# A change to a kernel

A Trainium2 kernel in raw Bass. Each change is traced through the code before it is run; then its result is given, and at the end why.

## The inputs

From the reference program:

~~~python
D_MODEL = 1024
BATCH = 1
SEQ = 1024
DEPTH = 1
D_MIX = D_MODEL
SSM_WIDTH = D_MIX // 2
SSM_GROUP = 16
SSM_GROUPS = SSM_WIDTH // SSM_GROUP
SSM_STATE = 64
MLA_HEADS = 4
QK_NOPE = 128
QK_ROPE = 64
QK_DIM = QK_NOPE + QK_ROPE
V_HEAD = 128
MLA_WIDTH = MLA_HEADS * V_HEAD
Q_LORA = 256
KV_LORA = 128
PLE_DIM = 256
ROPE_THETA = 10000.0
Q_BLOCK = 128
LN_EPS = 1e-5
RMS_EPS = 1e-6
DT_MIN = 1e-3
DT_MAX = 1e-1
MAX_POS_OFFSET = 4096
DEEPNORM_ALPHA = (2 * DEPTH) ** 0.25
DEEPNORM_BETA = (8 * DEPTH) ** -0.25
IN_SPLITS = (SSM_WIDTH, SSM_WIDTH, Q_LORA, KV_LORA, QK_ROPE, MLA_WIDTH)
D_IN = sum(IN_SPLITS)
IN_SPLIT_POINTS = tuple(int(v) for v in np.cumsum(IN_SPLITS)[:-1])
GRID_W = 64
HEAD_DIM = 64
N_HEADS_DIL = 8
N_HEADS_NA = 8
WIDTH_DIL = N_HEADS_DIL * HEAD_DIM
WIDTH_NA = N_HEADS_NA * HEAD_DIM
DIL_PATTERNS = ((128, 1), (512, 4), (2048, 16))
QUERY_BLOCK = 64
NA_ROWS_MAX = 8
NA_COLS = 16
T5_BUCKETS = 32
T5_MAX_DISTANCE = 1024
D_FF = 2816
CONV_WIDTH = 3
def setup_inputs(seed=0):
    out = dict(first_inputs(seed))
    for name, value in second_inputs(seed + 1).items():
        if name != "x":
            out[name + "_2"] = value
    return out
def setup_inputs(seed=0):
    import zlib
    import numpy as np
    out = dict(_drawn_inputs(seed))
    spreads = {}
    factors = {'a_re': 64.0,
     'a_im': 64.0,
     'log_dt': 64.0,
     'b_re': 64.0,
     'b_im': 64.0,
     'c_re': 64.0,
     'c_im': 64.0,
     'b_glu': 8.0,
     'q_norm_g': 8.0,
     'kv_norm_g': 8.0,
     'g_mix_2': 8.0,
     'g_ffn_2': 3.758,
     'conv_b_2': 8.0,
     'g_final_2': 2.704}
    for name, (base, spread) in spreads.items():
        noise = np.random.default_rng([zlib.crc32(name.encode()), seed]).standard_normal(out[name].shape)
        drawn = base * np.exp(spread * noise) if base else spread * noise
        out[name] = __import__('jax').numpy.asarray(drawn.astype(out[name].dtype))
    for name, factor in factors.items():
        out[name] = (out[name] * factor).astype(out[name].dtype)
    return out
~~~

## The kernel

This version passes the check below. Parts that the changes do not touch are left out, as marked.

~~~python
import math
from contextlib import ExitStack
import numpy as np
import concourse.bass as bass
from concourse import mybir
F32 = mybir.dt.float32
I32 = mybir.dt.int32
F32R = mybir.dt.float32r
ALU = mybir.AluOpType
ACT = mybir.ActivationFunctionType
P = 128
SEQ = 1024
D = 1024
FT = D // P
BANK = 512
# ... lines 16 to 24 left out
CHUNKS = SEQ // STEP
# ... lines 26 to 37 left out
for _name, _n in (("ln_emb_g", 8), ("ln_emb_b", 8), ("b_glu", 4), ("q_norm_g", 2), ("kv_norm_g", 1),
                  ("ln_g", 8), ("ln_b", 8), ("c", 8), ("b_ada", 48), ("g_mix", 8), ("g_ffn", 8),
                  ("conv_w", 3 * 2 * N_UP), ("conv_b", 2 * N_UP), ("g_final", 8)):
# ... lines 41 to 53 stand in the diff
        def cols(a, b, parts=P):
            if b <= FRONT * PAGE:
                return front[0:parts, a:b]
            return back[0:parts, a - FRONT * PAGE:b - FRONT * PAGE]
        def rounded_pages(name, a, n):
            return [nc.alloc_sbuf_tensor_at(f"{name}_{k}", [P, PAGE], F32R, offset=pages_at + at * PAGE * 4)[:, :]
                    for k, at in enumerate(range(a, a + n) if isinstance(a, int) else a)]
# ... lines 61 to 63 left out
        def page(a, n=1, off=0):
            return cols(a * PAGE + off, (a + n) * PAGE + off)
        def pages(a, n):
            return page(a, n).rearrange("p (k t) -> p k t", k=n)
        def two(b):
            return ps[:, b:b + 2, :].rearrange("p a b -> p (a b)")
# ... lines 70 to 90 left out
        ring = pages(0, RING)
        XN = pages(4, FT)
        XS = pages(12, 4)
        SS = page(12, 4).rearrange("p (i q n) -> p i q n", i=2, q=PAIRS)
        YF = pages(12, 4)
        GS = pages(16, 4)
        WB = page(20, 4).rearrange("p (i q n) -> p i q n", i=2, q=PAIRS)
        CQ = pages(20, 2)
# ... lines 99 to 101 left out
        GM = pages(24, 4)
# ... lines 103 to 108 left out
        _e0 = 40 * PAGE + 2 * PAIRS * 144
        EE = cols(_e0, _e0 + 2 * PAIRS * CHUNKS).rearrange("p (i q n) -> p i q n", i=2, q=PAIRS)
# ... lines 111 to 125 stand in the diff
        V2 = page(24, 4).rearrange("p (k d) -> p k d", k=8)
        OAT = pages(28, 4)
        DQ, DK, DVT = pages(28, 4), pages(24, 4), pages(38, 4)
# ... lines 129 to 132 left out
        QN2, ONT = pages(12, 4), pages(16, 4)
# ... lines 134 to 139 left out
        VTR = pages(16, 4)
        MRG, GT = pages(20, FT), pages(38, 2)
        U2_G, P1_G, U3_G, S2_G = (cols(40 * PAGE + BANK * k, 40 * PAGE + BANK * (k + 1)) for k in range(4))
        ACTV, UPB, UPC = pages(20, 6), pages(38, 2), pages(18, 2)
# ... lines 144 to 148 left out
        HV, HV2, H4 = pages(24, FT), pages(20, FT), pages(16, 4)
        X3, X4 = pages(12, FT), pages(4, FT)
        H_ALL = [nc.alloc_sbuf_tensor_at(n, [P, FT * PAGE], F32R, offset=pages_at + a * PAGE * 4)[:, :]
                 .rearrange("p (k t) -> p k t", k=FT) for n, a in (("h_high", 4), ("h_low", 42))]
        HH, HL = ([x[:, k, :] for k in range(FT)] for x in H_ALL)
# ... lines 154 to 162 stand in the diff
            m = (b - B_WPG) // 2
            if m == 2:
# ... lines 165 to 169 left out
        GATE_FIRST = rounded_pages("gate_first", 20, 2)
        AR = rounded_pages("ffn_parts", (32, 33, 40, 41, 12, 13, 14, 15), 8)
        WR_UP = rounded_pages("up_parts", (16, 17, 34, 36, 35, 37), 6)
# ... lines 173 to 185 left out
        WR_OUT = rounded_pages("out_parts", (34, 36, 35, 37, 32, 33), 6)
# ... lines 187 to 229 left out
        def attention_pe(pe, A, bufs, items, per_turn, turns, before):
# ... lines 231 to 276 left out
        def attention_dve(dve, A, bufs, items, per_turn, turns, scale, before):
            SBUF, PTB = bufs
            n, step, used = len(items), 0, 0
            for what in steps_of(items, per_turn, turns):
# ... lines 281 to 306 left out
                if 0 <= j < n:
# ... lines 308 to 314 left out
                    dve.tensor_copy(PTB[j % 2][:, 0:h], two(4)[:, 0:h]).then_inc(S(f"{A}_pt_dve"), 1)
# ... lines 316 to 322 left out
        def attention_act(act, A, bufs, items, scale):
            SBUF, PTB = bufs
            n = len(items)
            for i in range(n + LAG):
# ... lines 327 to 335 left out
                if 0 <= j < n:
                    w = items[j][2]
                    if w > P:
# ... lines 339 to 342 left out
                        act.activation(PTB[j % 2][:, BANK:BANK + h], two(4)[:, BANK:BANK + h], ACT.Copy)\
# ... lines 344 to 347 left out
        BUFS_1 = ([page(20), page(22), page(21)], [page(47), page(23)])
        PT_IN = [BUFS_1[0][2], BUFS_1[0][0]]
        BUFS_2 = ([page(32), page(33), page(34)], [page(35), page(36)])
        def mla_items():
            items = []
            for h in range(MLA_HEADS):
# ... lines 354 to 364 stand in the diff
            turns = [(OBUF[h % 2], GM[:, h, :], GM[:, h, :]) for h in range(MLA_HEADS)]
            return items, 8, turns
# ... lines 367 to 374 left out
        def dl_pe(pe):
            for u in range(DL_UNITS + DL_OUT):
                if u < DL_UNITS:
# ... lines 378 to 381 left out
                    for i in range(2):
                        h = slice(64 * i, 64 * i + 64)
# ... lines 384 to 456 left out
        def dl_act(act):
            for u in range(DL_UNITS + DL_OUT):
# ... lines 459 to 473 left out
                if o >= 0 and o % 4 == 3:
                    hp, half = divmod(o // 4, 2)
# ... lines 476 to 496 left out
        def na_pe(pe):
            for u in range(NA_UNITS + OUT_LAG):
                if u < NA_UNITS:
                    hp, m, c0, n = na_unit(u)
# ... lines 501 to 520 left out
                if 0 <= o < NA_UNITS:
                    hp, m, c0, n = na_unit(o)
# ... lines 523 to 533 left out
        def na_dve(dve):
            for u in range(NA_UNITS + OUT_LAG):
                if u < NA_UNITS:
                    hp, m, c0, n = na_unit(u)
# ... lines 538 to 561 left out
        def na_act(act):
            for u in range(NA_UNITS + OUT_LAG):
# ... lines 564 to 583 left out
                if o >= 0 and o % 4 == 3:
                    hp, half = divmod(o // 4, 2)
# ... lines 586 to 610 left out
        def tiles_to(N, k):
            names = list(NORMS)
            return sum(NORMS[x] for x in names[:names.index(N)]) + k
# ... lines 614 to 630 left out
        def norm_pe(pe, N, kts, src, ones_, centered, T, ready=None, parts=FT):
            if centered:
# ... lines 633 to 637 left out
                spread_tiles(pe, T[2][:, 0:256]).then_inc(S("norm_mean_spread"), 1)
            for k in range(kts):
                pe.wait_ge(S("norm_square"), tiles_to(N, k + 1))
                sum_tiles(pe, 2, ones_, T[k % 2], k == 0, k == kts - 1).then_inc(S("norm_square_used"), 1)
            pe.wait_ge(S("norm_rstd"), norms_to(N))
            spread_tiles(pe, T[2][:, 256:512]).then_inc(S("norm_spread"), 1)
# ... lines 644 to 649 left out
        def square_act(act, N, k, src, T):
# ... lines 651 to 654 left out
            act.activation(T[k % 2], src(k), ACT.Square).then_inc(S("norm_square"), 1)
        def square_dve(dve, N, k, T):
# ... lines 657 to 661 left out
            dve.tensor_tensor(T[2], T[0] if k == 1 else T[2], T[k % 2], ALU.add).then_inc(S("tile_added"), 1)
        def sum_pe(pe, N, T):
            pe.wait_ge(S("tile_added"), added_to(N, ADDED[N] - 1))
            sum_tiles(pe, 0, ones[:], T[2], True, False)
            for k in range(ADDED[N], FT):
                pe.wait_ge(S("norm_square"), squares_to(N, k + 1))
                sum_tiles(pe, 0, ones[:], T[k % 2], False, k == FT - 1).then_inc(S("norm_square_used"), 1)
            pe.wait_ge(S("norm_rstd"), norms_to(N))
            spread_tiles(pe, T[2][:, 256:512]).then_inc(S("norm_spread"), 1)
# ... lines 671 to 716 left out
        def final_scale_dve(dve, h, k):
            dve.wait_ge(S("norm_spread"), norms_to("final") + h)
            x = half_of(X4[:, k, :], h).rearrange("p (j t) -> p j t", j=2)
            dve.scalar_tensor_tensor(x, x, V("g_final", k), FINAL_SPREAD[h], ALU.mult, ALU.mult)\
                .then_inc(S("norm_ready"), 1)
# ... lines 722 to 725 left out
        def squares_act(act, N, kts, src, epscol, centered, T):
            for k in range(kts):
                if centered:
                    act.wait_ge(S("norm_centred"), centred_to(N, k + 1))
                if k >= 2:
                    act.wait_ge(S("norm_square_used"), tiles_to(N, k - 1))
                act.activation(T[k % 2], src(k), ACT.Square).then_inc(S("norm_square"), 1)
            act.wait_ge(S("norm_square_used"), tiles_to(N, kts))
            act.activation(T[2][:, 256:512], ps[:, 2, 0:256], ACT.Sqrt, bias=eps[:, epscol:epscol + 1])\
                .then_inc(S("norm_std"), 1)
        def norm_act(act, N, kts, src, dst, gain, bias, epscol, centered, T):
            squares_act(act, N, kts, src, epscol, centered, T)
            for k in range(kts):
                act.wait_ge(S("norm_scaled"), tiles_to(N, k + 1))
                if bias is None:
                    act.activation(dst(k), dst(k), ACT.Copy, scale=gain(k)).then_inc(S("norm_ready"), 1)
                else:
                    act.activation(dst(k), dst(k), ACT.Identity, scale=gain(k), bias=bias(k))\
                        .then_inc(S("norm_ready"), 1)
# ... lines 745 to 748 left out
        def rstd_dve(dve, N, kts, src, centered, T, between=None):
            if centered:
                dve.wait_ge(S("norm_mean"), centred_to(N, FT) // FT)
                dve.tensor_copy(T[2][:, 0:256], ps[:, 0, 0:256]).then_inc(S("norm_stat_read"), 1)
# ... lines 753 to 759 left out
            dve.reciprocal(T[2][:, 256:512], T[2][:, 256:512]).then_inc(S("norm_rstd"), 1)
# ... lines 761 to 779 left out
        def latent_sums_pe(pe, i):
            pe.wait_ge(S("norm_square"), tiles_to("kv_norm", i + 1))
            ones_ = ones_q if i else ones_kv
            sum_tiles(pe, 7, ones_[:], TEMPS_2[i % 2], i < 2, i != 1).then_inc(S("norm_square_used"), 1)
        def latent_spread_pe(pe, N):
            pe.wait_ge(S("norm_rstd"), norms_to(N))
            if N == "q_norm":
                pe.wait_ge(S("norm_scaled"), tiles_to("kv_norm", 1))
            else:
                pe.wait_ge(S("z_free"), 16)
# ... lines 790 to 793 left out
        def latent_square_act(act, i):
            if i == 2:
                act.wait_ge(S("norm_square_used"), tiles_to("kv_norm", 1))
            act.activation(TEMPS_2[i % 2], latent(i)[0], ACT.Square).then_inc(S("norm_square"), 1)
        def latent_root_act(act, N, i):
            act.wait_ge(S("norm_square_used"), tiles_to("kv_norm", i + 1))
# ... lines 800 to 802 left out
        def latent_gain_act(act, i):
            x, _, gain = latent(i)
            act.wait_ge(S("norm_scaled"), tiles_to("kv_norm", i + 1))
            act.activation(x, x, ACT.Copy, scale=gain).then_inc(S("norm_ready"), 1)
# ... lines 807 to 915 left out
        def _(sp):
# ... lines 917 to 938 left out
            def slot_free(b):
# ... lines 940 to 942 left out
                if KINDS[o - B_WOUT] == "summed":
                    X = UP if o >= B_UP else OUT if o >= B_WOUT2 else GATES
                    n, half = divmod(o - X.base, 2)
# ... lines 946 to 995 left out
            def gates_out(n):
                sp.wait_ge(S("block_act"), GATES.act["s", 2 * n + 1] if n < FIRST else GATES.act["v", n])
                for half in range(2):
                    sp.dma_start(gate_spill[2 * n + half], GT[:, half, :]).then_inc(S("gates_out"), 16)
# ... lines 1000 to 1042 left out
            for h in range(2):
                for k in range(FT):
                    sp.wait_ge(S("norm_ready"), tiles_to("final", 8 * h + k + 1))
# ... lines 1046 to 1054 left out
        def _(pool):
# ... lines 1056 to 1088 left out
            pool.wait_ge(S("norm_ready"), tiles_to("q_norm", 2))
            for half in range(2):
                pool.dma_start(page(46)[64 * half:64 * half + 64, :], KR[0:64, :]).then_inc(S("kr_landed"), 16)
                pool.dma_start(page(47)[64 * half:64 * half + 64, :], KR[64:128, :]).then_inc(S("kr_landed"), 16)
            pool.wait_ge(S("dve_step"), DVE_STEP["cm_zero"])
            pool.dma_start(CM[:, SEQ - P:SEQ], t["causal"]).then_inc(S("cm_landed"), 16)
# ... lines 1095 to 1103 left out
            for k in range(4):
                pool.tensor_tensor(MH[k], GS[:, k, :], zero[:, 0:1].to_broadcast((P, PAGE)), ALU.add)\
                    .then_inc(S("pool_step"), 1)
                pool.wait_ge(S("pool_step"), POOL_STEP["zero"] + k + 1)
                pool.tensor_tensor(ML[k], GS[:, k, :], MH[k].bitcast(F32), ALU.subtract).then_inc(S("gs_split"), 1)
# ... lines 1109 to 1114 stand in the diff
                pool.wait_ge(S(f"w_landed{b % RING}"), i * (16 * per // RING) + 16 * (b // RING + 1))
                if (n >= 2 or per) and b < B_DOWN:
# ... lines 1117 to 1147 left out
                pool.tensor_tensor(low, raw, high.bitcast(F32), ALU.subtract).then_inc(S("w_split"), 1)
# ... lines 1149 to 1168 left out
                else:
                    split(B_WPG + x)
# ... lines 1171 to 1177 stand in the diff
            split_stage(B_V1, 4, 1)
            for j in range(8):
# ... lines 1180 to 1190 left out
            def gate_first(u):
                at, n = slice((u - 22) % 4 * 256, (u - 22) % 4 * 256 + 256), nth(B_MERGE)
# ... lines 1193 to 1196 left out
                if u < 26:
                    ins = pool.tensor_tensor(GATE_FIRST[0][:, at], raw, zero[:, 0:1].to_broadcast((P, 256)), ALU.add)
                else:
                    pool.wait_ge(S("w_high"), n + 1)
                    ins = pool.tensor_tensor(GATE_FIRST[1][:, at], raw, GATE_FIRST[0][:, at].bitcast(F32), ALU.subtract)
# ... lines 1202 to 1205 left out
            def split_sums(X, free):
                split0 = parts_before(X)
                for s, (n, p) in enumerate(X.order):
# ... lines 1209 to 1213 left out
                    if p == 1:
# ... lines 1215 to 1217 left out
                        pool.tensor_tensor(a11, a11, a21, ALU.subtract).then_inc(S("block_sum"), 1)
                    if p == (2 if X is OUT else 1):
# ... lines 1220 to 1224 left out
                        pool.tensor_tensor(s2, a22, a11, ALU.subtract).then_inc(S("block_sum"), 1)
# ... lines 1226 to 1237 left out
        def _(act):
            act.dma_start(small[:, 0:3 * PAIRS], t["ssm"][:, 0:3 * PAIRS]).then_inc(S("vec_landed"), 16)
            act.dma_start(vec[:], t["vec"]).then_inc(S("vec_landed"), 16)
            for h in range(4):
                act.dma_start(XN[:, 2 * h:2 * h + 2, :], t["xT"].rearrange("(k p) t -> p k t", p=P)
# ... lines 1243 to 1255 left out
            act.activation(sm(8), sm(5), ACT.Sin, scale=0.5).then_inc(S("act_step"), 1)
            act.wait_ge(S("eps_set"), 2)
# ... lines 1258 to 1263 stand in the diff
                if tile < 4:
                    dst = dst.rearrange("p (s n) -> p n s", s=STEP)
                    src = src.rearrange("p (n s) -> p n s", s=STEP)
                act.activation(dst, src, func).then_inc(S("z_free"), 1)
# ... lines 1268 to 1272 left out
            act.wait_ge(S("z_free"), 4)
# ... lines 1274 to 1301 left out
            act.activation(SIN, COS, ACT.Sin).then_inc(S("act_step"), 1)
            act.activation(page(47), COS, ACT.Sin, scale=0.5).then_inc(S("act_step"), 1)
            for x in range(24, 32):
# ... lines 1305 to 1314 left out
                    latent_root_act(act, "q_norm", 2)
                if x == 28:
# ... lines 1317 to 1337 stand in the diff
                    .then_inc(S("glu_sig"), 1)
            act.activation(na_sum[:, 0:1], eps[:, 0:1], ACT.Exp)
# ... lines 1340 to 1346 stand in the diff
            for m in range(8):
                act.wait_ge(S("u_ready"), m + 1)
                act.activation(UH[m], XN[:, m, :], ACT.Copy).then_inc(S("u_high"), 1)
            ada_read(16, 8)
            def pg_high(m):
                b = B_WPG + 2 * m
                act.wait_ge(S(f"w_landed{b % RING}"), 16 * (b // RING + 1))
                act.wait_ge(S("w_used"), B_WOUT + whole(b) - (2 if m < 5 else 1))
# ... lines 1355 to 1361 stand in the diff
            ada_read(24, 8)
            act.activation(stat[:, 0:1], eps[:, 0:1], ACT.Sqrt)
# ... lines 1364 to 1369 left out
            def biased(k):
                act.wait_ge(S("norm_scaled"), scaled_to(("z", k)))
                act.activation(HV[:, k, :], X2[:, k, :], ACT.Identity, bias=V("ln_b", k)).then_inc(S("norm_ready"), 1)
# ... lines 1373 to 1385 left out
            def mixed_high(k):
                act.wait_ge(S("norm_scaled"), scaled_to(("m", k)))
                act.activation(HH[k], X2[:, k, :], ACT.Identity, scale=gains[:, k:k + 1], bias=ada[:, k:k + 1])\
                    .then_inc(S("norm_ready"), 1)
# ... lines 1390 to 1420 left out
            for j in range(2):
                act.wait_ge(S("dil_v_tiles"), j + 1)
                act.activation(DVT[:, j, :], two(2 * j), ACT.Copy).then_inc(S("dil_v_act"), 1)
# ... lines 1424 to 1449 left out
            def partial(X, n, p, dst, before):
                act.wait_ge(S("tile_done"), X.done(n, p))
                if before:
                    act.wait_ge(S("block_dve"), before)
                act.activation(dst, ps[:, up_bank(n), :], ACT.Copy).then_inc(S("block_act"), 1)
            def gate_whole(i):
# ... lines 1456 to 1458 left out
                act.activation(GT[:, i % 2, :], two(2 * i), ACT.Sigmoid).then_inc(S("block_act"), 1)
# ... lines 1460 to 1549 left out
            for k in range(FT):
                act.wait_ge(S("norm_scaled"), tiles_to("rms_ffn", k + 1))
                act.activation(HH[k], HV2[:, k, :], ACT.Identity, scale=gains[:, 8 + k:9 + k], bias=ada[:, 24 + k:25 + k])\
                    .then_inc(S("h_high"), 1)
            for k in range(FT):
                act.activation(HV2[:, k, :], HV2[:, k, :], ACT.Identity, scale=gains[:, 8 + k:9 + k],
                               bias=ada[:, 24 + k:25 + k]).then_inc(S("norm_ready"), 1)
# ... lines 1557 to 1568 left out
            def centre(n, half, src):
                if n > 0:
                    act.wait_ge(S("ffn_ready"), n)
                act.activation(UPB[:, half, :], src, ACT.Identity, scale=one(conv, n + (2 + half) * N_UP),
                               bias=one(conv, n + (6 + half) * N_UP)).then_inc(S("block_act"), 1)
# ... lines 1574 to 1588 left out
            for half in range(2):
                act.wait_ge(S("tile_done"), UP_TILE + half + 1)
# ... lines 1591 to 1663 left out
        def _(dve):
            chain = [0]
            def link(ins):
                chain[0] += 1
                ins.then_inc(S("dve_chain"), 1)
                dve.wait_ge(S("dve_chain"), chain[0])
            def tt(o, a, b, op):
                link(dve.tensor_tensor(o, a, b, op))
# ... lines 1672 to 1693 left out
            dve.sem_inc(S("ones_set"), 1)
# ... lines 1695 to 1699 left out
            dve.sem_inc(S("dve_step"), 1)
# ... lines 1701 to 1755 left out
            dve.sem_inc(S("dve_step"), 1)
# ... lines 1757 to 1769 left out
            dve.sem_inc(S("dve_step"), 1)
# ... lines 1771 to 1784 left out
            dve.sem_inc(S("dve_step"), 1)
# ... lines 1786 to 1792 left out
            dve.sem_inc(S("dve_step"), 1)
# ... lines 1794 to 1810 left out
            n1 = slice(0, CHUNKS - 1)
# ... lines 1812 to 1814 left out
            tt(S0[:, :, 1:], T2[:, :, n1], S0[:, :, 1:], ALU.subtract)
            tt(T2[:, :, n1], S1[:, :, n1], E0[:, :, n1], ALU.mult)
            tt(S1[:, :, 1:], T2[:, :, n1], T1[:, :, n1], ALU.add)
            link(dve.memset(S0[:, :, 0:1], 0.0))
            link(dve.memset(S1[:, :, 0:1], 0.0))
            dve.sem_inc(S("dve_step"), 1)
            pos_i = page(47).bitcast(I32)
            dve.wait_ge(S("pos_landed"), 16)
            link(dve.tensor_copy(COS, pos_i))
            dve.wait_ge(S("consts_landed"), 64)
            link(dve.tensor_scalar(COS, COS, rope_c[:, 0:1], None, ALU.mult))
            reduce_angle(COS, SIN)
            dve.sem_inc(S("dve_step"), 1)
            dve.wait_ge(S("act_step"), ACT_STEP["rope_sin"])
            link(dve.tensor_scalar(SIN, SIN, rope_c[:, 1:2], None, ALU.mult))
            tt(COS, page(47), page(47), ALU.mult)
            link(dve.tensor_scalar(COS, COS, -2.0, 1.0, ALU.mult, ALU.add))
            latent_dve(dve, "kv_norm", (0,))
            latent_dve(dve, "q_norm", (1, 2))
# ... lines 1834 to 1858 stand in the diff
                                       GS[:, m, :].rearrange("p (n s) -> p s n", s=STEP),
                                       page(20 + m % 2).rearrange("p (s n) -> p s n", s=STEP), ALU.mult))
                dve.sem_inc(S("glu_used"), 1)
# ... lines 1862 to 1870 left out
            attention_dve(dve, "mla", BUFS_1, *mla_items(), MLA_SCALE, last_gated)
# ... lines 1872 to 1879 stand in the diff
                dve.wait_ge(S("u_high"), k + 1)
                dve.tensor_tensor(UL[k], XN[:, k, :], UH[k].bitcast(F32), ALU.subtract).then_inc(S("u_split"), 1)
            link(dve.scalar_tensor_tensor(small[:, 272:280], VV("ln_g"), 1.0 / D, VV("ln_g"), ALU.mult, ALU.mult))
            link(dve.scalar_tensor_tensor(small[:, 280:288], VV("ln_g"), 1.0 / D, VV("ln_b"), ALU.mult, ALU.mult))
            tt(B_SQUARE, VV("ln_b"), VV("ln_b"), ALU.mult)
            for weights, x in ((SUM_G2, small[:, 272:280]), (SUM_GB, small[:, 280:288])):
                link(dve.tensor_copy(weights, x.unsqueeze(2).to_broadcast((P, FT, 32))))
            for i in range(2):
                for j in range(4):
# ... lines 1889 to 1891 left out
                    dve.tensor_tensor(X2[:, m, :], XN[:, m, :], X2[:, m, :], ALU.add)\
# ... lines 1893 to 1899 left out
            def modulation_1():
# ... lines 1901 to 1903 left out
                dve.sem_inc(S("gains_made"), 1)
# ... lines 1905 to 1917 left out
            def mean_square():
                dve.wait_ge(S("norm_square_used"), tiles_to("rms_mix", FT))
# ... lines 1920 to 1922 left out
                dve.sem_inc(S("mean_square"), 1)
# ... lines 1924 to 1934 left out
            def mixed_norm(k):
                dve.wait_ge(S("norm_stat_read"), 4)
                dve.wait_ge(S("norm_ready"), y_ready(k))
                dve.tensor_tensor(X2[:, k, :], HV[:, k, :], RSTD_MIX, ALU.mult).then_inc(S("norm_scaled"), 1)
            def low_mix(k):
                dve.wait_ge(S("h_high"), k + 1)
                dve.tensor_tensor(HL[k], H4[:, k % 4, :], HH[k].bitcast(F32), ALU.subtract).then_inc(S("h_split"), 1)
# ... lines 1942 to 1955 left out
            for j in range(2, 4):
                dve.wait_ge(S("dil_v_tiles"), j + 1)
                dve.tensor_copy(DVT[:, j, :], two(2 * j)).then_inc(S("dil_v_dve"), 1)
# ... lines 1959 to 1973 left out
            dve.sem_inc(S("gains_made"), 1)
# ... lines 1975 to 1978 left out
            def sum_4(X, n):
# ... lines 1980 to 1982 left out
                dve.tensor_tensor(a12, a12, s2, ALU.subtract).then_inc(S("block_dve"), 1)
# ... lines 1984 to 1997 left out
            def branch_low(k):
                dve.wait_ge(S("h_high"), H_BRANCH + k + 1)
                dve.tensor_tensor(BL[k], OAT[:, k, :] if k < 4 else ONT[:, k - 4, :], BH[k].bitcast(F32),
                                  ALU.subtract).then_inc(S("h_split"), 1)
# ... lines 2002 to 2034 left out
            def out_low(what, dst, src, high):
                dve.wait_ge(S("h_high"), OUT_PART[what])
                dve.tensor_tensor(dst, src, high.bitcast(F32), ALU.subtract).then_inc(S("h_split"), 1)
            def out_t(what, dst, a, b):
                dve.tensor_tensor(dst, a, b, ALU.subtract).then_inc(S("block_dve"), 1)
                dve.wait_ge(S("block_dve"), OUT.dve[what])
            def out_sum(n, p, what, tile, t):
# ... lines 2042 to 2049 left out
                if what in ("c21", "c12"):
                    dve.wait_ge(S("block_dve"), OUT.dve[what, n])
                    dve.sem_inc(S("x3_ready"), 1)
            def merged(m):
# ... lines 2054 to 2057 left out
                dve.tensor_tensor(a, a, two(bank), ALU.mult).then_inc(S("branch_read"), 1)
                dve.tensor_tensor(b, b, two(bank + 2), ALU.mult).then_inc(S("branch_read"), 1)
# ... lines 2060 to 2124 left out
            low(H_FFN, lambda k: HV2[:, k, :], lambda k: dve.wait_ge(S("norm_ready"), tiles_to("rms_ffn", k + 1)))
            def t_sum(i, dst, a, b):
                dve.tensor_tensor(dst, a, b, ALU.subtract).then_inc(S("block_dve"), 1)
                dve.wait_ge(S("block_dve"), UP.dve["t", i])
            def t_low(i):
                dve.wait_ge(S("h_high"), H_UP + i)
                dve.tensor_tensor(T_LOW[i - 1], T_SUM[i - 1] if i < 4 else quarter(HV2, 1, 0),
                                  T_HIGH[i - 1].bitcast(F32), ALU.subtract).then_inc(S("h_split"), 1)
            def taps(n, half, src):
                y = UPB[:, half, :]
                dve.wait_ge(S("block_act"), centred_up(n, half))
                dve.scalar_tensor_tensor(y[:, 1:], src[:, :SEQ - 1], one(conv, n + (half * N_UP)), y[:, 1:],
                                         ALU.mult, ALU.add).then_inc(S("block_dve"), 1)
                dve.wait_ge(S("block_dve"), UP.dve["left_" + "vg"[half], n])
                dve.scalar_tensor_tensor(y[:, :SEQ - 1], src[:, 1:], one(conv, n + ((4 + half) * N_UP)),
                                         y[:, :SEQ - 1], ALU.mult, ALU.add).then_inc(S("block_dve"), 1)
# ... lines 2141 to 2217 left out
        def _(pe):
# ... lines 2219 to 2281 left out
            with_ada((0, 8), 0, 0, "z_tile", "z_free", xn,
                     lambda k: pe.wait_ge(S("norm_ready"), tiles_to("ln_emb", k + 1)))
# ... lines 2284 to 2303 left out
            with_ada((8, 12), 0, 0, "z_tile", "z_free", xn)
# ... lines 2305 to 2315 left out
            with_ada((12, 16), 0, 0, "z_tile", "z_free", xn)
            pe.wait_ge(S("dve_step"), DVE_STEP["states_ready"])
            pe.wait_ge(S("tm_landed"), 16 * STEP)
            for x in range(24, 32):
                pe.wait_ge(S("ssm_ps_read"), x - 1)
                r, odd = (x - 24) // 2, x % 2
                h = slice(64 * odd, 64 * odd + 64)
# ... lines 2323 to 2339 left out
            pe.wait_ge(S("norm_scaled"), tiles_to("q_norm", 2))
            pe.wait_ge(S("norm_ready"), tiles_to("kv_norm", 1))
            b = B_UKV
# ... lines 2343 to 2373 stand in the diff
                    pe.wait_ge(S("ssm_ps_read"), 32)
# ... lines 2375 to 2396 stand in the diff
                block_landed(B_PP + m // 4)
# ... lines 2398 to 2409 stand in the diff
            def split_with_ada(base, a0, done, free, before, high, low, first, ready, columns):
                for m in range(first, 8):
                    n = nth(base + 2 * m)
                    pe.wait_ge(S("w_split"), n + 1)
# ... lines 2414 to 2420 stand in the diff
            split_with_ada(B_WOUT, 16, "wo_tile", "u_ready", "pp_free", MH, ML, 0, mixed,
                           [{}] + [{4: 16 + m} for m in range(7)])
            for m in range(2):
                pe.wait_ge(S("w_split"), nth(B_WPG + 2 * m) + 1)
                pe.wait_ge(S("u_ready"), 7 + m)
                for k in range(FT):
                    if m == 0:
                        pe.wait_ge(S("u_high"), k + 1)
                    for i, w_ in enumerate(w_parts_1(B_WPG + 2 * m)):
                        for nt in range(2):
                            pe.matmul(ps[:, 2 * m + nt, :], w_[:, k * P:(k + 1) * P], UH[k][:, nt * BANK:(nt + 1) * BANK],
                                      start=k == 0 and i == 0, stop=False)
            for k in range(FT):
                pe.wait_ge(S("u_split"), k + 1)
                for m in range(2):
                    for nt in range(2):
                        mm = pe.matmul(ps[:, 2 * m + nt, :], w_parts_1(B_WPG + 2 * m)[0][:, k * P:(k + 1) * P],
                                       UL[k][:, nt * BANK:(nt + 1) * BANK], start=False, stop=k == FT - 1)
                        if k == FT - 1 and m and nt == 0:
                            mm.then_inc(S("w_used"), 1)
                    if k == FT - 1:
                        mm.then_inc(S("pg_tile"), 1)
                if k == 5:
                    ada_column(24, "raw_used")
            split_with_ada(B_WPG, 24, "pg_tile", "pg_free", "u_ready", UH, UL, 2, None,
                           {2: {4: 25}, 3: {}, 4: {2: 26, 4: 27}, 5: {}, 6: {0: 28, 6: 29}, 7: {6: 30}})
# ... lines 2447 to 2455 left out
            for k in range(FT):
                pe.wait_ge(S("norm_square"), tiles_to("ln_1", k + 1))
# ... lines 2458 to 2508 left out
            def values(A, base):
# ... lines 2510 to 2520 left out
                for b in range(4):
                    pe.wait_ge(S("w_split"), nth(base + b) + 1)
                    if A == "dil" and b == 0:
                        for k in range(2):
                            pe.wait_ge(S("norm_ready"), y_ready(k, "h"))
# ... lines 2526 to 2540 left out
                pe.sem_inc(S("w_used"), 1)
# ... lines 2542 to 2597 left out
            pe.sem_inc(S("w_used"), 1)
# ... lines 2599 to 2620 left out
            pe.sem_inc(S("w_used"), 1)
# ... lines 2622 to 2654 left out
            def up_first():
# ... lines 2656 to 2674 left out
                pe.wait_ge(S("norm_scaled"), tiles_to("rms_ffn", FT))
            up_first()
            for half in range(2):
                n = nth(B_UP + 2 + half)
                pe.wait_ge(S("w_split"), n + 1)
                products(4 + 2 * half, *w_parts_up(2 + half), HH, HL, "w_used").then_inc(S("tile_done"), 1)
# ... lines 2681 to 2811 left out
~~~

## The check

Each version is built for the chip and then run in the instruction-level simulator with its race detector on. The run must end, and the outputs must be finite and agree with the reference within bounds. A version can fail by a data race, a semaphore race, a deadlock, NaN or inf, wrong values, a read of memory that it has not written, or a refusal by the build. The simulator fills memory that was never written with NaN and refuses most reads of bytes that still belong to an earlier tile.

## Change 1, to the kernel above

~~~diff
--- before.py
+++ after.py
@@ -41,13 +41,20 @@
     VEC[_name] = (_at, _n)
     _at += _n
 N_VEC = _at
+ONE_COUNT = {"kv_tile": ("z_tile", 16), "q_tile": ("z_tile", 28), "qr_tile": ("z_tile", 32), "glu_tile": ("z_tile", 34),
+             "pp_tile": ("z_tile", 38), "wo_tile": ("z_tile", 46), "pg_tile": ("z_tile", 54),
+             "kv_free": ("z_free", 16), "q_free": ("z_free", 28), "yg_ready": ("z_free", 32), "glu_sig": ("z_free", 36),
+             "pp_free": ("z_free", 40)}
 def program(nc, t, out):
     with ExitStack() as ctx:
         sems = {}
         def S(name):
+            name = ONE_COUNT.get(name, (name, 0))[0]
             if name not in sems:
                 sems[name] = ctx.enter_context(nc.semaphore(name))
             return sems[name]
+        def T(name, n):
+            return S(name), ONE_COUNT[name][1] + n if name in ONE_COUNT else n
         front = ctx.enter_context(nc.sbuf_tensor("front", [P, FRONT * PAGE], F32))
         back = ctx.enter_context(nc.sbuf_tensor("back", [P, (PAGES - FRONT) * PAGE], F32))
         pages_at = nc.sbuf_base - PAGES * PAGE * 4
@@ -111,15 +118,19 @@
         _bc = 48 * PAGE + 512
         BC = cols(_bc, _bc + 4 * 256).rearrange("p (i q c) -> p i q c", i=4, q=PAIRS)
         KB = cols(_bc + 1024, _bc + 1024 + 512).rearrange("p (i q c) -> p i q c", i=2, q=PAIRS)
-        QN, QR, KN = pages(28, 4), pages(32, 4), pages(36, 4)
+        QNH, QNL = rounded_pages("q_high", 28, 4), rounded_pages("q_low", 4, 4)
+        KNH, KNL = rounded_pages("k_high", 36, 4), rounded_pages("k_low", 8, 4)
+        QRS = rounded_pages("q_rot_parts", 32, 4)
+        KRH, KRL = rounded_pages("k_rot_high", 44, 1)[0], rounded_pages("k_rot_low", 46, 1)[0]
         VT = pages(40, 4).rearrange("p k (a d) -> p (k a) d", a=2)
-        KROT, CM = page(44), page(45)
+        CM = page(45)
         COS, SIN = page(48), page(49)
         OBUF = [page(12 + i).rearrange("p (k d) -> p k d", k=8) for i in range(2)]
         PP = pages(28, FT)
         X2, X2_SUM = pages(42, FT), page(15)
         def sm(x):
             return small[:, x * PAIRS:(x + 1) * PAIRS]
+        xn_dram = nc.dram_tensor("embedded", (P, FT, SEQ), F32, kind="Internal").ap()
         x_dram = nc.dram_tensor("ssm_in_by_feature", (512, SEQ), F32, kind="Internal").ap()
         y_dram = nc.dram_tensor("ssm_out_by_feature", (512, SEQ), F32, kind="Internal").ap()
         K2 = pages(20, 4)
@@ -154,9 +165,9 @@
         WR = rounded_pages("w_parts", 34, 4)
         WR_LAST = rounded_pages("w_parts_last", 42, 2)
         WR_1 = rounded_pages("w_parts_1", 36, 4)
-        MH, ML = rounded_pages("mix_high", (15, 46, 48, 49, 42, 43, 44, 45), 8), \
+        MH, ML = rounded_pages("mix_high", (15, 14, 48, 49, 42, 43, 44, 45), 8), \
             rounded_pages("mix_low", (16, 17, 18, 19, 24, 25, 26, 27), 8)
-        UH, UL = rounded_pages("u_high", (12, 13, 14, 20, 21, 22, 23, 40), 8), \
+        UH, UL = rounded_pages("u_high", (12, 13, 41, 20, 21, 22, 23, 40), 8), \
             rounded_pages("u_low", (16, 17, 18, 19, 24, 25, 26, 27), 8)
         WR_PG = rounded_pages("w_parts_pg", (48, 49), 2)
         def w_parts_1(b):
@@ -354,11 +365,15 @@
                 for qb in range(8):
                     w = (qb + 1) * P
                     q = slice(qb * P, (qb + 1) * P)
-                    sc = []
-                    for c0 in range(0, w, BANK):
-                        c1 = min(w, c0 + BANK)
-                        sc.append((c0, c1, QN[:, h, q], KN[:, h, c0:c1], True, False))
-                        sc.append((c0, c1, QR[:, h, q], KROT[:, c0:c1], False, True))
+                    sc, half = [], slice(64 * (h % 2), 64 * (h % 2) + 64)
+                    wide = 256 if qb == 0 else 768 if qb == 4 else w
+                    for c0 in range(0, wide, BANK):
+                        c1 = min(wide, c0 + BANK)
+                        sc.append((c0, c1, QNH[h][:, q], KNH[h][:, c0:c1], True, False))
+                        sc.append((c0, c1, QNH[h][:, q], KNL[h][:, c0:c1], False, False))
+                        sc.append((c0, c1, QNL[h][:, q], KNH[h][:, c0:c1], False, False))
+                        sc.append((c0, c1, QRS[h][:, q], KRH[:, c0:c1], False, False))
+                        sc.append((c0, c1, QRS[h][half, q], KRL[half, c0:c1], False, True))
                     items.append((sc, CM[:, SEQ - w:SEQ], w,
                                   lambda k, h=h: VT[:, k, h * P:(h + 1) * P], P,
                                   OBUF[h % 2][:, qb, :]))
@@ -1109,6 +1124,8 @@
             for k in range(2):
                 pool.wait_ge(S("mla_turned"), 30 + k)
                 pool.dma_start(PT_IN[k], t["pT"][k * P:(k + 1) * P, :]).then_inc(S("p_landed"), 16)
+            pool.wait_ge(S("mla_turned"), 32)
+            pool.dma_start(XN, xn_dram).then_inc(S("xn_back"), 16)
             pool.wait_ge(S("mla_out"), 32)
             def split(b, i=0, per=0):
                 n, more = nth(b), KINDS[b - B_WOUT:b - B_WOUT + per].count("split")
@@ -1171,7 +1188,7 @@
             pool.memset(relb[0:33, :], 1.0).then_inc(S("pool_step"), 1)
             pool.wait_ge(S("pool_step"), POOL_STEP["relb_ones"])
             pool.dma_start(relb[0:32, :], t["rel_bias"]).then_inc(S("relb_landed"), 16)
-            pool.wait_ge(S("pg_tile"), 8)
+            pool.wait_ge(*T("pg_tile", 8))
             pool.memset(page(22)[0:HEADS2, :], MASKED).then_inc(S("pool_step"), 1)
             pool.dma_start(page(20, 2)[0:33, :], t["onehot"]).then_inc(S("onehot_landed"), 16)
             pool.wait_ge(S("ple_ready"), 8)
@@ -1258,6 +1275,8 @@
             act.activation(stat[:, 0:1], eps[:, 0:1], ACT.Sqrt)
             norm_act(act, "ln_emb", FT, lambda k: XN[:, k, :], lambda k: XN[:, k, :],
                      lambda k: V("ln_emb_g", k), lambda k: V("ln_emb_b", k), 0, True, TEMPS_1)
+            act.wait_ge(S("norm_ready"), tiles_to("ln_emb", FT))
+            act.dma_start(xn_dram, XN).then_inc(S("xn_in_dram"), 16)
             def z(tile, dst, func):
                 act.wait_ge(S("z_tile"), tile + 1)
                 src = two(2 * (tile % 2))
@@ -1317,21 +1336,21 @@
                     latent_gain_act(act, 1)
                     latent_gain_act(act, 2)
             for m in range(4):
-                act.wait_ge(S("kv_tile"), m + 1)
-                act.activation(KN[:, m, :], two(2 * (m % 2)), ACT.Copy).then_inc(S("kv_free"), 1)
+                act.wait_ge(*T("kv_tile", m + 1))
+                act.activation(KNH[m], two(2 * (m % 2)), ACT.Copy).then_inc(S("kv_free"), 1)
             ada_read(0, 16)
             for kt in range(8):
-                act.wait_ge(S("kv_tile"), 4 + kt + 1)
+                act.wait_ge(*T("kv_tile", 4 + kt + 1))
                 act.activation(VT[:, kt, :], ps[:, kt % 4, :], ACT.Copy).then_inc(S("kv_free"), 1)
             act.wait_ge(S("y_in_dram"), 16 * STEP)
             for m in range(4):
-                act.wait_ge(S("q_tile"), m + 1)
-                act.activation(QN[:, m, :], two(2 * (m % 2)), ACT.Copy).then_inc(S("q_free"), 1)
+                act.wait_ge(*T("q_tile", m + 1))
+                act.activation(QNH[m], two(2 * (m % 2)), ACT.Copy).then_inc(S("q_free"), 1)
             act.wait_ge(S("yf_landed"), 16)
             for k in range(4):
                 act.activation(YF[:, k, :], YF[:, k, :], ACT.Gelu_apprx_tanh).then_inc(S("yg_ready"), 1)
             for m in range(4):
-                act.wait_ge(S("glu_tile"), m + 1)
+                act.wait_ge(*T("glu_tile", m + 1))
                 if m >= 2:
                     act.wait_ge(S("glu_used"), m - 1)
                 act.activation(page(20 + m % 2), two(2 * (m % 2)), ACT.Sigmoid, bias=V("b_glu", m))\
@@ -1340,7 +1359,7 @@
             attention_act(act, "mla", BUFS_1, mla_items()[0], MLA_SCALE)
             act.wait_ge(S("mla_scores_read"), 32 + MLA_HEADS)
             for m in range(8):
-                act.wait_ge(S("pp_tile"), m + 1)
+                act.wait_ge(*T("pp_tile", m + 1))
                 act.activation(PP[:, m, :], two(2 * (m % 2)), ACT.Copy).then_inc(S("pp_free"), 1)
                 if m % 2:
                     act.activation(MH[4 + m // 2], GM[:, m // 2, :], ACT.Copy).then_inc(S("gm_high"), 1)
@@ -1355,7 +1374,7 @@
                 act.wait_ge(S("w_high"), nth(b))
                 act.activation(w_parts_1(b)[0], ring[:, b % RING, :], ACT.Copy).then_inc(S("w_high"), 1)
             for m in range(8):
-                act.wait_ge(S("pg_tile"), m + 1)
+                act.wait_ge(*T("pg_tile", m + 1))
                 act.activation(X2[:, m, :], two(2 * (m % 2)), ACT.Sigmoid).then_inc(S("pg_free"), 1)
                 for h in {0: (3,), 1: (4,), 3: (5,), 4: (6,), 5: (7,)}.get(m, ()):
                     pg_high(h)
@@ -1834,25 +1853,34 @@
             dve.wait_ge(S("norm_ready"), tiles_to("q_norm", 2))
             link(dve.memset(CM, 0.0))
             dve.sem_inc(S("dve_step"), 1)
-            link(dve.memset(QR, 0.0))
+            dve.wait_ge(S("xn_in_dram"), 16)
+            dve.wait_ge(S("z_tile"), 16)
+            for m in range(4):
+                dve.wait_ge(*T("kv_free", m + 1))
+                dve.tensor_tensor(KNL[m], two(2 * (m % 2)), KNH[m].bitcast(F32), ALU.subtract).then_inc(S("k_low"), 1)
             dve.wait_ge(S("kr_landed"), 64)
             dve.wait_ge(S("ssm_ps"), 32)
-            tt(KROT, page(46), COS, ALU.mult)
-            tt(page(46), page(47), SIN, ALU.mult)
-            tt(KROT, KROT, page(46), ALU.add)
+            tt(page(46), page(46), COS, ALU.mult)
+            tt(page(47), page(47), SIN, ALU.mult)
+            tt(page(46), page(46), page(47), ALU.add)
+            link(dve.tensor_copy(KRH, page(46)))
+            tt(KRL, page(46), KRH.bitcast(F32), ALU.subtract)
+            for m in range(4):
+                dve.wait_ge(*T("q_free", m + 1))
+                dve.tensor_tensor(QNL[m], two(2 * (m % 2)), QNH[m].bitcast(F32), ALU.subtract).then_inc(S("q_low"), 1)
             for m in range(2):
-                dve.wait_ge(S("qr_tile"), m + 1)
+                dve.wait_ge(*T("qr_tile", m + 1))
+                tt(page(47), two(4 * m), COS, ALU.mult)
+                tt(page(22), two(4 * m + 2), SIN, ALU.mult)
+                dve.sem_inc(S("qr_free"), 1)
+                tt(page(47), page(47), page(22), ALU.add)
                 for i in range(2):
-                    h = slice(64 * i, 64 * i + 64)
-                    tt(QR[h, 2 * m + i, :], two(4 * m)[h, :], COS[h, :], ALU.mult)
-                tt(page(46), two(4 * m + 2), SIN, ALU.mult)
-                dve.sem_inc(S("qr_free"), 1)
-                for i in range(2):
-                    h = slice(64 * i, 64 * i + 64)
-                    tt(QR[h, 2 * m + i, :], QR[h, 2 * m + i, :], page(46)[h, :], ALU.add)
+                    own, other = slice(64 * i, 64 * i + 64), slice(64 - 64 * i, 128 - 64 * i)
+                    link(dve.tensor_copy(QRS[2 * m + i][own, :], page(47)[own, :]))
+                    tt(QRS[2 * m + i][other, :], page(47)[own, :], QRS[2 * m + i][own, :].bitcast(F32), ALU.subtract)
             dve.sem_inc(S("dve_step"), 1)
             def gated(m):
-                dve.wait_ge(S("glu_sig"), m + 1)
+                dve.wait_ge(*T("glu_sig", m + 1))
                 tt(page(20 + m % 2), page(20 + m % 2), YF[:, m, :], ALU.mult)
             def gated_state(m):
                 link(dve.tensor_tensor(GS[:, m, :].rearrange("p (n s) -> p s n", s=STEP),
@@ -1872,8 +1900,9 @@
             for k in range(4):
                 dve.wait_ge(S("gm_high"), k + 1)
                 dve.tensor_tensor(ML[4 + k], GM[:, k, :], MH[4 + k].bitcast(F32), ALU.subtract).then_inc(S("gm_split"), 1)
+            dve.wait_ge(S("xn_back"), 16)
             for m in range(8):
-                dve.wait_ge(S("wo_tile"), m + 1)
+                dve.wait_ge(*T("wo_tile", m + 1))
                 dve.scalar_tensor_tensor(XN[:, m, :], XN[:, m, :], ALPHA, two(2 * (m % 2)),
                                          ALU.mult, ALU.add).then_inc(S("u_ready"), 1)
             for k in range(8):
@@ -2343,31 +2372,35 @@
             block_landed(B_UKV)
             for m in range(4):
                 if m >= 2:
-                    pe.wait_ge(S("kv_free"), m - 1)
+                    pe.wait_ge(*T("kv_free", m - 1))
+                    pe.wait_ge(S("k_low"), m - 1)
                 tile(2 * (m % 2), b % RING, lambda k: CKV, kts=1, at=m * P).then_inc(S("kv_tile"), 1)
                 if m == 0:
                     ada_column(15, "w_used")
             for kt in range(8):
                 if kt == 0:
-                    pe.wait_ge(S("kv_free"), 4)
+                    pe.wait_ge(*T("kv_free", 4))
+                    pe.wait_ge(S("k_low"), 4)
                 if kt >= 4:
-                    pe.wait_ge(S("kv_free"), kt + 1)
+                    pe.wait_ge(*T("kv_free", kt + 1))
                 mm = pe.matmul(ps[:, kt % 4, :], CKV[:, kt * P:(kt + 1) * P], ring[:, b % RING, BANK:2 * BANK],
                                start=True, stop=True).then_inc(S("kv_tile"), 1)
-            pe.wait_ge(S("kv_tile"), 12)
+            pe.wait_ge(*T("kv_tile", 12))
             pe.sem_inc(S("w_used"), 1)
             pe.wait_ge(S("norm_ready"), tiles_to("q_norm", 2))
-            pe.wait_ge(S("kv_free"), 12)
+            pe.wait_ge(*T("kv_free", 12))
             block_landed(B_UQ)
             for m in range(4):
                 if m >= 2:
-                    pe.wait_ge(S("q_free"), m - 1)
+                    pe.wait_ge(*T("q_free", m - 1))
+                    pe.wait_ge(S("q_low"), m - 1)
                 mm = tile(2 * (m % 2), B_UQ % RING, lambda k: CQ[:, k, :], kts=2, at=m * P, step=BANK)
                 mm.then_inc(S("q_tile"), 1)
-            pe.wait_ge(S("q_tile"), 4)
+            pe.wait_ge(*T("q_tile", 4))
             pe.sem_inc(S("w_used"), 1)
             block_landed(B_UQ + 1)
-            pe.wait_ge(S("q_free"), 4)
+            pe.wait_ge(*T("q_free", 4))
+            pe.wait_ge(S("q_low"), 4)
             for m in range(2):
                 if m == 1:
                     pe.wait_ge(S("ada_read"), 1)
@@ -2375,22 +2408,22 @@
                 tile(4 * m, (B_UQ + 1) % RING, lambda k: CQ[:, k, :], kts=2, at=m * P, step=BANK)
                 tile(4 * m + 2, (B_UQ + 1) % RING, lambda k: CQ[:, k, :], kts=2, at=(2 + m) * P, step=BANK)\
                     .then_inc(S("qr_tile"), 1)
-            pe.wait_ge(S("qr_tile"), 2)
+            pe.wait_ge(*T("qr_tile", 2))
             pe.sem_inc(S("w_used"), 1)
-            pe.wait_ge(S("yg_ready"), 4)
+            pe.wait_ge(*T("yg_ready", 4))
             pe.wait_ge(S("qr_free"), 1)
             for m in range(4):
                 block_landed(B_GLU + m // 2)
                 if m >= 2:
-                    pe.wait_ge(S("glu_sig"), m - 1)
+                    pe.wait_ge(*T("glu_sig", m - 1))
                 mm = tile(2 * (m % 2), (B_GLU + m // 2) % RING, lambda k: YF[:, k, :], kts=4,
                           at=(m % 2) * P, step=2 * P)
                 mm.then_inc(S("glu_tile"), 1)
                 if m % 2:
-                    pe.wait_ge(S("glu_tile"), m + 1)
+                    pe.wait_ge(*T("glu_tile", m + 1))
                     pe.sem_inc(S("w_used"), 1)
             pe.wait_ge(S("dve_step"), DVE_STEP["rotary_ready"])
-            attention_pe(pe, "mla", BUFS_1, *mla_items(), lambda i: pe.wait_ge(S("glu_sig"), 3 + i) if i < 2 else None)
+            attention_pe(pe, "mla", BUFS_1, *mla_items(), lambda i: pe.wait_ge(*T("glu_sig", 3 + i)) if i < 2 else None)
             pe.wait_ge(S("mla_scores_read"), 32 + MLA_HEADS - 1)
             pe.wait_ge(S("p_landed"), 32)
             for m in range(8):
@@ -2398,12 +2431,12 @@
                 if m == 1:
                     pe.wait_ge(S("mla_scores_read"), 32 + MLA_HEADS)
                 elif m >= 2:
-                    pe.wait_ge(S("pp_free"), m - 1)
+                    pe.wait_ge(*T("pp_free", m - 1))
                 mm = tile(2 * (m % 2), (B_PP + m // 4) % RING, lambda k: PT_IN[k], kts=2,
                           at=(m % 4) * P, step=BANK)
                 mm.then_inc(S("pp_tile"), 1)
                 if m % 4 == 3:
-                    pe.wait_ge(S("pp_tile"), m + 1)
+                    pe.wait_ge(*T("pp_tile", m + 1))
                     pe.sem_inc(S("w_used"), 1)
             def mixed(k):
                 pe.wait_ge(S("gs_split" if k < 4 else "gm_split"), k % 4 + 1)
@@ -2414,7 +2447,7 @@
                     if m >= 2:
                         pe.wait_ge(S(free), m - 1)
                     else:
-                        pe.wait_ge(S(before), 7 + m)
+                        pe.wait_ge(*T(before, 7 + m))
                     products(2 * (m % 2), *w_parts_1(base + 2 * m), high, low, "w_used" if m else None,
                              None if m else ready, columns=columns[m]).then_inc(S(done), 1)
                 ada_last(a0 + 7, "raw_used", "w_used")
~~~

### Trace

1. Hunks in order.
 - `ONE_COUNT`, `S`, `T`: ten tile and free names collapse onto `z_tile` and `z_free` with offsets.
 - Views: `QNH` 28-31, `QNL` 4-7, `KNH` 36-39, `KNL` 8-11, `QRS` 32-35, `KRH` 44, `KRL` 46; new DRAM `embedded`.
 - `MH[1]` moves from page 46 to 14; `UH[2]` from 14 to 41.
 - `mla_items`: five products per chunk, `wide` columns.
 - Pool: `XN` reloaded after `mla_turned` 32 (`xn_back`); `pg_tile` wait.
 - ACT: `XN` saved (`xn_in_dram`); `KNH`, `QNH` evacuated; waits through `T`.
 - DVE: low parts (`k_low`, `q_low`), rotary parts, temporaries 47 and 22, `xn_back` wait.
 - PE: waits through `T`, added `k_low`, `q_low`; `split_with_ada` uses `T(before, ...)`.

2. Offsets. PE increments `z_tile` 16 times for z, then kv 4+8=12 (28), q 4 (32), qr 2 (34), glu 4 (38), pp 8 (46), wo 8 (54), pg 8 (62). The table has 16, 28, 32, 34, 38, 46, 54. ACT increments `z_free` 16, then kv 12 (28), q 4 (32), yg 4 (36), glu_sig 4 (40), pp. The table has 16, 28, 32, 36, 40. All agree.

3. Can merged increments meet a wait wrongly? The tail increments of `z_tile` are all PE matmuls, and the Trainium skill's tensor page says matmuls complete in program order. Those of `z_free` are ACT instructions on a strict FIFO queue. PE already needs `z_free` 16 in `latent_spread_pe`, so any earlier z increments precede the later groups. No second engine adds to either count in the printed tail.

4. Does an untranslated wait remain? `split_with_ada` keeps `pe.wait_ge(S(free), m - 1)`. Its `free` values are `"u_ready"` and `"pg_free"`, neither in `ONE_COUNT`. Its `before` values are `"pp_free"`, giving 47 and 48, and `"u_ready"`, plain. `T` parses as a pair whose second item is the conditional, so unmapped names work. Functions with a parameter `T` only index it. Omitted lines cannot be checked for old names.

5. Saving `XN`. ACT: `act.wait_ge(S("norm_ready"), tiles_to("ln_emb", FT))`, then the DMA, so all eight tiles are complete. Both sides are (128, 8, 1024) F32. `KNL` and `QNL` overwrite pages 4-11: could PE still be reading `xn`? DVE waits `xn_in_dram` 16 and `z_tile` 16, the last z product. That closes both readers.

6. k evacuation. m=0: PE writes banks 0,1; ACT writes `KNH[0]`, `z_free` 17; DVE waits 17, reads banks 0,1 and writes `KNL[0]`. m=2: PE waits `z_free` 17 and `k_low` 1 before reusing banks 0,1. m=3 needs 18 and 2. kt=0 needs 20 and `k_low` 4. ACT meanwhile reads only the other pair. No same-bank overlap arises between ACT and DVE, since DVE starts each pair after ACT has ended there.
 q: the same with `q_low`; qr m=0 on banks 0-3 waits `q_free` 4 and `q_low` 4.

7. Deadlock? PE's kv loop now needs DVE. DVE before that loop needs q_norm `norm_ready`, the saved `XN` and `z_tile` 16, all issued ahead of kv. Its `kr_landed` and `ssm_ps` 32 waits come after the k loop; the SSM products precede kv on PE. ACT then waits `y_in_dram`, as previously, before q; nothing printed feeding it waits for `q_low`. qr m=1 waits `ada_read` and `ssm_ps_read`. No cycle is visible.

8. k rotary. Pool fills both halves of 46 with `KR[0:64]` and of 47 with `KR[64:128]`. DVE forms the sum in 46 with linked operations, copies to `KRH`, then `KRL` overwrites 46 element on element from the same addresses. Each link waits for completion, which answers the vector page's warning about same-engine reads.

9. q rotary. m=0 uses banks 0-3, m=1 banks 4-7. For head 2m+i, `own` gets the high part and `other` gets `page(47)[own]` minus high. Are these legal? Both inputs start at partition 0, or both at 64, so the two-quadrant hang of the Trainium skill's vector page does not apply; that page's held rule treats the output's start quadrant separately from the inputs'. Both halves of each `QRS` page are written, so the removed memset leaves no hole.

10. Is page 22 free as a temporary? `WB` covers 20-23, but `CQ` already occupies 20-21 by then, and `ssm_ps` 32 has been awaited. If an omitted latent view lies on 22, its PE use ends with kv and its pool use with `kr_landed` 64; both precede the DVE write, which follows `qr_tile`. Page 22 as a score buffer comes only after `rotary_ready`. Page 47 becomes `PTB[0]` under that same gate.

11. Product arithmetic. Nope: high·high, high·low, low·high. `QRS`·`KRH` over 128 rows gives high·high in `own` and low·high in `other`, because `KRH` repeats the rotated key. The last product, `QRS[h][half]`·`KRL[half]`, has `half` equal to `own` since h%2=i. Only low·low is dropped. Start is on the first and stop on the fifth product of each chunk. The K=64 operands share start 0 or 64, one start per head, and PE waits for `mla_scores_read` before it reuses a score pair, so two different partial row tiles never meet unordered in one bank.

12. `wide`. qb=0: w 128, columns 0-256, one bank. qb=3: 512. qb=4: w 640, chunks 0-512 and 512-768. qb=7: 0-512, 512-1024. Sources have 1024 columns and no chunk exceeds 512. The extra columns stay in the score bank and the mask operand keeps w.

13. Readiness for PE. It waited `kv_free`, `k_low`, `q_free`, `q_low` itself; `KRH`, `KRL`, `QRS` are linked before the `rotary_ready` step. Every part is ordered, and every operand is an F32R view written by an F32R output.

14. Reload. Pool waits `mla_turned` 32 and overwrites 4-11. Existing waits 30 and 31 free score buffers 2 and 0, matching items 29 and 30 modulo 3, so 32 is item 31's transposes. PE issues scores ahead of them and completes in order, so `QNL` and `KNL` reads are over. Is the DRAM read ordered after the write? `xn_in_dram` → DVE → `k_low` → PE → `mla_turned` → pool. DVE waits `xn_back` 16 before using `XN`. This closes.

15. Page moves. 46 must live through MLA as `KRL`, while pool splits `GS` meanwhile, hence `MH[1]` on 14. `YF[2]` was there; `OBUF` takes only 12 and 13. `MH[0]` on 15 replaces `YF[3]`, whose final gating follows `YF[2]`'s on DVE; the pool's exact wait stands in omitted lines, but completed `GS[3]` implies both reads are over.
 `MH[1]` is read through wo, so `UH[2]` cannot share 14. It goes to 41, a `VT` page dead after MLA. `PP` ends at 35, `WR_1` at 39, `UH[7]` is 40, `X2` starts at 42. `DVT` 38-41 comes later and already had to respect `UH[7]`. An omitted temporary on 41 cannot be excluded.

16. Forecast: no fault follows from the printed lines. The riskiest new access is the reload of `XN` over `KNL` and `QNL`, closed by `pool.wait_ge(S("mla_turned"), 32)` and the chain in step 14. Residual risk lies in unseen uses of pages 14, 22 and 41. The version is expected to pass.

Verdict before the run: it passes the check (chance of passing: 82 in 100).

### Result

The version passed the check. It also gave the right result on a Trainium2 chip.

## Why change 1 passed

A near version failed with a data race:

~~~text
RaceCondition: Single-core race (core 0)
WRITE(k_rot_low_0_70) without proper synchronization with prior op WRITE(back) that updates yf_landed to 16, but this WRITE only waited on yf_landed >= 0. The prior op is SDMA packets on SWDGE queue 0 (qPoolDynamic) engines 0,1,2,3,4,5,6,7,8,9,10,11,12,13,14,15 (#30 on engine 0).
Prior Instruction I-1079 :  PL DMACopy wait:S[y_in_dram]>=128 out=[dt.float32@back_set:[[38912, 128], [1024, 4], [1, 1024]]] in=[dt.float32@ssm_out_by_feature_set:[[1024, 128], [131072, 4], [1, 1024]]] queue=qPoolDynamic mode=Copy oob_is_err=True cce_op=AluOpType.bypass single_packet=False ant_dge_precooked=False  update:S[yf_landed]+=16
[cut]
~~~

From that version to this one:

~~~diff
--- before.py
+++ after.py
@@ -122,5 +122,5 @@
         KNH, KNL = rounded_pages("k_high", 36, 4), rounded_pages("k_low", 8, 4)
         QRS = rounded_pages("q_rot_parts", 32, 4)
-        KRH, KRL = rounded_pages("k_rot_high", 44, 1)[0], rounded_pages("k_rot_low", 14, 1)[0]
+        KRH, KRL = rounded_pages("k_rot_high", 44, 1)[0], rounded_pages("k_rot_low", 46, 1)[0]
         VT = pages(40, 4).rearrange("p k (a d) -> p (k a) d", a=2)
         CM = page(45)
@@ -166,7 +166,7 @@
         WR_LAST = rounded_pages("w_parts_last", 42, 2)
         WR_1 = rounded_pages("w_parts_1", 36, 4)
-        MH, ML = rounded_pages("mix_high", (15, 46, 48, 49, 42, 43, 44, 45), 8), \
+        MH, ML = rounded_pages("mix_high", (15, 14, 48, 49, 42, 43, 44, 45), 8), \
             rounded_pages("mix_low", (16, 17, 18, 19, 24, 25, 26, 27), 8)
-        UH, UL = rounded_pages("u_high", (12, 13, 14, 20, 21, 22, 23, 40), 8), \
+        UH, UL = rounded_pages("u_high", (12, 13, 41, 20, 21, 22, 23, 40), 8), \
             rounded_pages("u_low", (16, 17, 18, 19, 24, 25, 26, 27), 8)
         WR_PG = rounded_pages("w_parts_pg", (48, 49), 2)
@@ -1872,7 +1872,7 @@
                 dve.wait_ge(*T("qr_tile", m + 1))
                 tt(page(47), two(4 * m), COS, ALU.mult)
-                tt(page(46), two(4 * m + 2), SIN, ALU.mult)
+                tt(page(22), two(4 * m + 2), SIN, ALU.mult)
                 dve.sem_inc(S("qr_free"), 1)
-                tt(page(47), page(47), page(46), ALU.add)
+                tt(page(47), page(47), page(22), ALU.add)
                 for i in range(2):
                     own, other = slice(64 * i, 64 * i + 64), slice(64 - 64 * i, 128 - 64 * i)
~~~

`KRL` could most easily have broken on its page. `YF = pages(12, 4)` covers pages 12 to 15, and a Pool-queue DMA fills them once `y_in_dram` reaches 128. DVE writes `KRL` after waiting for `kr_landed` 64 and `ssm_ps` 32; neither waits for `yf_landed`.

The near version put `k_rot_low` on page 14, the third `YF` page. Its message names that pair: the write of `k_rot_low_0_70` against the DMA into `back`, updating `yf_landed`, with the writer having waited only for `yf_landed >= 0`. The rule comes from the message and the code: a write must be ordered after the DMA, here by a wait on the DMA's semaphore, its own or through a chain of waits, before it reuses the DMA's destination.

Here `rounded_pages("k_rot_low", 46, 1)` moves it to page 46. Pool's fill of that page ends in `kr_landed` 64, and `tt(KRL, page(46), KRH.bitcast(F32), ALU.subtract)` follows linked DVE work. Since page 46 must now last through the MLA scores, the q temporary becomes `page(22)`, and `MH[1]`, which Pool writes from `GS`, goes to 14. `MH[1]` is still read while `UH` is written, so `UH[2]` goes to 41. `MH[1]` on 14 comes after the `YF` load because gating reads `YF` through `glu_sig` before `GS` is made; Pool's own wait is in left-out lines.

The trace in hindsight. The forecast was right. Steps 8 and 15 decided it: `KRL` is made on page 46 behind `kr_landed` 64, and page 46 "must live through MLA as `KRL`". Neither step tests why page 14 would fail as its home, namely the `YF` load.

Step 1 is incomplete: its "ten tile and free names" leaves out `yg_ready` and `glu_sig`. `ONE_COUNT` holds twelve names, seven mapped to `z_tile` and five to `z_free`. Step 2's offsets recount correctly.

Step 10 guessed at a latent view on page 22. Steps 7, 14 and 15 rested partly on left-out lines: what feeds `y_in_dram`, who increments `mla_turned`, and Pool's wait before splitting `GS`. The pass settles the doubts about pages 14, 22 and 41 for the simulator; the chip's right result is separate evidence.

To carry over. When a new long-lived buffer is given a page, list every DMA that lands there, and check that the new writer is ordered after each earlier one, for example by its own wait on that DMA's semaphore or through a chain of waits. Then follow each buffer displaced by the choice to its new page in the same way.
